# A change to a kernel

A Trainium2 kernel in Tile. Each change is traced through the code before it is run; then its result is given, and at the end why.

## The inputs

From the reference program:

~~~python
D_MODEL = 1024
BATCH = 1
SEQ = 256
DEPTH = 2
MEM_LEN = 256
POOL_WIDTH = 512
POOL_GROUPS = 4
POOL_WINDOWS = (2, 4, 8, 16)
POOL_GROUP_DIM = POOL_WIDTH // POOL_GROUPS
SGU_WIDTH = 512
SGU_GROUPS = 4
SGU_GROUP_DIM = SGU_WIDTH // SGU_GROUPS
CHUNK = 128
IN_COLS = POOL_WIDTH + 2 * SGU_WIDTH + 2 * D_MODEL
XATTN_HEADS = 4
XATTN_HEAD_DIM = D_MODEL // XATTN_HEADS
D_FF = 2816
N_EXPERTS = 8
TOP_K = 2
D_FF_EXPERT = 3584
N_DENSE = (DEPTH + 1) // 2
N_MOE = DEPTH // 2
EPS = 1e-6
kernel_name = "hybrid_pool_sgu_xattn_moe_trunk"
_drawn_inputs = setup_inputs
def setup_inputs(seed: int = 0) -> dict:
    key = jax.random.key(seed)
    ks = jax.random.split(key, 32)
    f32 = jnp.float32
    def nrm(k, shape, scale):
        return jax.random.normal(k, shape, f32) * scale
    def gain(k, shape):
        return 1.0 + 0.02 * jax.random.normal(k, shape, f32)
    return {
        "x": nrm(ks[0], (BATCH, SEQ, D_MODEL), 1.0),
        "mem": nrm(ks[1], (BATCH, MEM_LEN, D_MODEL), 1.0),
        "norm_mem": gain(ks[2], (D_MODEL,)),
        "norm_mix": gain(ks[3], (DEPTH, D_MODEL)),
        "w_in": nrm(ks[4], (DEPTH, D_MODEL, IN_COLS), D_MODEL ** -0.5),
        "pool_mix": nrm(ks[5], (DEPTH, POOL_GROUPS, POOL_GROUP_DIM, POOL_GROUP_DIM), POOL_GROUP_DIM ** -0.5),
        "pool_scale": 1.0 + 0.1 * jax.random.normal(ks[6], (DEPTH, POOL_WIDTH), f32),
        "sgu_ln_g": gain(ks[7], (DEPTH, SGU_WIDTH)),
        "sgu_ln_b": nrm(ks[8], (DEPTH, SGU_WIDTH), 0.02),
        "w_spatial": nrm(ks[9], (DEPTH, SGU_GROUPS, CHUNK, CHUNK), CHUNK ** -0.5),
        "b_spatial": 1.0 + 0.1 * jax.random.normal(ks[10], (DEPTH, SGU_GROUPS, CHUNK), f32),
        "w_branch_a": nrm(ks[11], (DEPTH, POOL_WIDTH, D_MODEL), POOL_WIDTH ** -0.5),
        "w_branch_b": nrm(ks[12], (DEPTH, SGU_WIDTH, D_MODEL), SGU_WIDTH ** -0.5),
        "w_out": nrm(ks[13], (DEPTH, D_MODEL, D_MODEL), D_MODEL ** -0.5),
        "norm_xattn": gain(ks[14], (DEPTH, D_MODEL)),
        "w_xq": nrm(ks[15], (DEPTH, D_MODEL, D_MODEL), D_MODEL ** -0.5),
        "w_xkv": nrm(ks[16], (DEPTH, D_MODEL, 2 * D_MODEL), D_MODEL ** -0.5),
        "w_xo": nrm(ks[17], (DEPTH, D_MODEL, D_MODEL), D_MODEL ** -0.5),
        "norm_ffn": gain(ks[18], (DEPTH, D_MODEL)),
        "w_ff_gu": nrm(ks[19], (N_DENSE, D_MODEL, 2 * D_FF), D_MODEL ** -0.5),
        "w_ff_down": nrm(ks[20], (N_DENSE, D_FF, D_MODEL), D_FF ** -0.5),
        "w_router": nrm(ks[21], (N_MOE, D_MODEL, N_EXPERTS), D_MODEL ** -0.5),
        "w_moe_gu": nrm(ks[22], (N_MOE, N_EXPERTS, D_MODEL, 2 * D_FF_EXPERT), D_MODEL ** -0.5),
        "w_moe_down": nrm(ks[23], (N_MOE, N_EXPERTS, D_FF_EXPERT, D_MODEL), D_FF_EXPERT ** -0.5),
        "norm_final": gain(ks[24], (D_MODEL,)),
    }
def setup_inputs(seed=0):
    import zlib
    import numpy as np
    out = dict(_drawn_inputs(seed))
    spreads = {}
    factors = {'norm_mem': 4.905,
     'sgu_ln_g': 4.553,
     'sgu_ln_b': 4.648,
     'norm_xattn': 8.0,
     'norm_final': 8.166,
     'norm_ffn': 2.996}
    for name, (base, spread) in spreads.items():
        noise = np.random.default_rng([zlib.crc32(name.encode()), seed]).standard_normal(out[name].shape)
        drawn = base * np.exp(spread * noise) if base else spread * noise
        out[name] = __import__('jax').numpy.asarray(drawn.astype(out[name].dtype))
    for name, factor in factors.items():
        out[name] = (out[name] * factor).astype(out[name].dtype)
    return out
~~~

## The kernel

This version passes the check below.

~~~python
from contextlib import ExitStack
import numpy as np
import concourse.bass as bass
import concourse.tile as tile
from concourse import mybir
from concourse.bass import ds
from concourse._compat import with_exitstack
F32 = mybir.dt.float32
F32R = mybir.dt.float32r
I32 = mybir.dt.int32
U32 = mybir.dt.uint32
AF = mybir.ActivationFunctionType
ALU = mybir.AluOpType
AX = mybir.AxisListType
PSUM = bass.MemoryType.PSUM
D = 1024
T = 256
NT = 2
KB = 8
DEPTH = 2
HEADS = 4
D_FF = 2816
NE = 8
D_FE = 3584
EPS = 1e-6
WINDOWS = (2, 4, 8, 16)
BIG = 4096.0
NJ = D_FF // 256
EJ = D_FE // 512
EC = 6 * EJ
C_B0 = 0
C_B1 = C_B0 + 512
C_OFF = C_B1 + 512
C_TRI = C_OFF + 64
C_IOTA = C_TRI + 128
C_END = C_IOTA + 128
S_WSP = 0
S_MIX = 512
S_END = 1024
V_SCALE = 0
V_BSP = 4
V_END = 8
WEIGHT_BUFS = {"raw": 8, "whi": 7, "wlo": 7}
ACT_BUFS = {"w4": 5, "w2": 9, "r8": 4, "sel": 2}
class Trunk:
    def __init__(self, ctx, tc, a, out):
        self.tc, self.nc, self.a, self.out = tc, tc.nc, a, out
        ep = ctx.enter_context
        self.cp = ep(tc.tile_pool(name="const", bufs=1))
        self.wp = Slots(ep(tc.tile_pool(name="weights", bufs=1)), WEIGHT_BUFS)
        self.ap = Slots(ep(tc.tile_pool(name="act", bufs=1)), ACT_BUFS)
        self.sp = ep(tc.tile_pool(name="small", bufs=4))
        self.pp = ep(tc.tile_pool(name="psum", bufs=8, space=PSUM))
        self.cst = self.cp.tile([128, C_END], F32, name="cst")
        self.x = [self.cp.tile([128, D], F32, name=f"x{t}") for t in range(NT)]
        self.nhalf = self.cp.tile([128, 1], F32, name="nhalf")
        self.ident = self.cp.tile([128, 128], F32, name="ident")
        self.scl = self.cp.tile([128, DEPTH * V_END], F32, name="scl")
        self.mem_r = [self.cp.tile([128, 1], F32, name=f"mem_r{t}") for t in range(NT)]
    def bank(self):
        return self.pp.tile([128, 512], F32, name="bank", tag="bank")
    def small(self, n, dt=F32):
        return self.sp.tile([128, n], dt, name=f"small{n}", tag=f"small{n}{dt}")
    def weights(self, src):
        nc = self.nc
        raw = self.wp.tile([128, 2048], F32, name="raw", tag="raw")
        nc.sync.dma_start(raw, src)
        res = []
        for h in range(2):
            r = raw[:, h * 1024:(h + 1) * 1024]
            hi = self.wp.tile([128, 2, 512], F32R, name="whi")
            lo = self.wp.tile([128, 2, 512], F32R, name="wlo")
            nc.scalar.activation(hi.rearrange("p a b -> p (a b)"), r, AF.Copy)
            nc.vector.tensor_tensor(lo.rearrange("p a b -> p (a b)"), r,
                                    hi.rearrange("p a b -> p (a b)").bitcast(F32),
                                    op=ALU.subtract)
            res.append((hi, lo))
        return res
    def mm3(self, ps, a, w, start, stop):
        mm = self.nc.tensor.matmul
        mm(ps, a[0], w[0], start=start, stop=False)
        mm(ps, a[0], w[1], start=False, stop=False)
        mm(ps, a[1], w[0], start=False, stop=stop)
    def split(self, hi, lo, src):
        self.nc.scalar.activation(hi, src, AF.Copy)
        self.nc.vector.tensor_tensor(lo, src, hi.bitcast(F32), op=ALU.subtract)
    def chunks(self, w, idx):
        res = []
        for i in idx:
            res += self.weights(w[i])
        return res
    def accumulate(self, ps, lhs, halves, k0=0, first=True, last=True):
        n = 2 * len(halves)
        for j in range(n):
            hi, lo = halves[j // 2]
            self.mm3(ps, lhs(k0 + j), (hi[:, j % 2], lo[:, j % 2]), first and j == 0, last and j == n - 1)
        return ps
    def block(self, lhs, w, i, nchunk, halves=()):
        halves = list(halves)
        def one(t):
            if not halves:
                halves.extend(self.chunks(w, range(i * nchunk, (i + 1) * nchunk)))
            return self.accumulate(self.bank(), lhs[t], halves)
        return [lambda: one(0), lambda: one(1)]
    def rstd(self, ms, r=None):
        v = self.small(1)
        self.nc.vector.tensor_scalar_add(v, ms, EPS)
        r = self.small(1) if r is None else r
        self.nc.gpsimd.tensor_tensor(r, v, self.nhalf, op=ALU.pow)
        return r
    def gain(self, pool, row):
        g = pool.tile([128, D], F32, name="gain", tag="w4")
        self.nc.sync.dma_start(g, bass.AP(tensor=row.tensor, offset=row.offset,
                                          ap=[[0, 128], [1, D]]))
        return g
    def rms(self, pool, x, g):
        nc = self.nc
        hn = pool.tile([128, D], F32, name="hn", tag="w4")
        ms = self.small(1)
        nc.scalar.activation(hn, x, AF.Square, scale=1.0 / 32.0, accum_out=ms)
        r = self.rstd(ms)
        nc.vector.scalar_tensor_tensor(hn, x, r, g, op0=ALU.mult, op1=ALU.mult)
        return hn
    def new_t(self, pool, tag="r8"):
        v = pool.tile([128, 2, KB, 128], F32R, name="tsplit", tag=tag)
        return v[:, 0], v[:, 1]
    def transpose_half(self, src, q, dst, scale=None):
        ps = self.bank()
        for i in range(4):
            k = 4 * q + i
            self.nc.tensor.transpose(ps[:, i * 128:(i + 1) * 128], src[:, k * 128:(k + 1) * 128], self.ident)
        h = dst[0][:, 4 * q:4 * q + 4].rearrange("p a b -> p (a b)")
        l = dst[1][:, 4 * q:4 * q + 4].rearrange("p a b -> p (a b)")
        if scale is None:
            self.split(h, l, ps)
        else:
            self.nc.scalar.activation(h, ps, AF.Copy, scale=scale)
            self.nc.vector.scalar_tensor_tensor(l, ps, scale, h.bitcast(F32), op0=ALU.mult, op1=ALU.subtract)
    def transposed(self, pool, src, tag="r8"):
        dst = self.new_t(pool, tag)
        for q in range(2):
            self.transpose_half(src, q, dst)
        return self.by_block(*dst)
    @staticmethod
    def by_block(hi, lo):
        return lambda k: (hi[:, k], lo[:, k])
    @staticmethod
    def by_cols(hi, lo, t):
        return lambda k: (hi[:, k, t * 128:(t + 1) * 128], lo[:, k, t * 128:(t + 1) * 128])
    def residual(self, ps, t, n):
        xs = self.x[t][:, n * 512:(n + 1) * 512]
        self.nc.vector.tensor_tensor(xs, xs, ps, op=ALU.add)
    def mixer_params(self, l):
        nc, a, P = self.nc, self.a, self.ap
        prm = P.tile([128, S_END], F32, name="prm", tag="w4")
        nc.sync.dma_start(prm, a["prm"][l])
        lnp = P.tile([128, 2, 512], F32, name="lnp", tag="w4")
        row = a["ln"][l]
        nc.sync.dma_start(lnp.rearrange("p a b -> p (a b)"),
                          bass.AP(tensor=row.tensor, offset=row.offset, ap=[[0, 128], [1, 1024]]))
        wsp = P.tile([128, 4, 128], F32, name="wsp", tag="w2")
        nc.gpsimd.affine_select(wsp, prm[:, S_WSP:S_WSP + 512].rearrange("p (g t) -> p g t", g=4),
                                pattern=[[0, 4], [1, 128]], compare_op=ALU.is_ge, fill=0.0,
                                base=0, channel_multiplier=-1)
        return prm, lnp, wsp
    def mixer(self, l, h, prm, lnp, wsp):
        nc, a, P = self.nc, self.a, self.ap
        w = a["w_in"][l]
        c = self.cst
        def act(ps, func, name, scale=1.0):
            s = P.tile([128, 512], F32, name=name, tag="w2")
            nc.scalar.activation(s, ps, func, scale=scale)
            return s
        p = [act(f(), AF.Copy, "p") for f in self.block(h, w, 0, 2)]
        ga = [[act(f(), AF.Tanh, "gate", 0.5) for f in self.block(h, w, 3, 2)]]
        pooled = []
        for q in range(2):
            ps = self.bank()
            for i in range(2):
                g = 2 * q + i
                cs = slice(g * 128, (g + 1) * 128)
                o = i * 256
                nc.tensor.matmul(ps[:, o:o + 128], p[0][:, cs],
                                 c[:, C_B0 + g * 128:C_B0 + (g + 1) * 128], start=True, stop=True)
                nc.tensor.matmul(ps[:, o + 128:o + 256], p[1][:, cs],
                                 c[:, C_B1 + g * 128:C_B1 + (g + 1) * 128], start=True, stop=False)
                nc.tensor.matmul(ps[:, o + 128:o + 144], p[0][:, cs],
                                 c[:, C_OFF + g * 16:C_OFF + (g + 1) * 16], start=False, stop=True)
            pooled.append(act(ps, AF.Copy, "pooled"))
        ga.append([act(f(), AF.Tanh, "gate", 0.5) for f in self.block(h, w, 4, 2)])
        asp = P.tile([128, 2, 4, T], F32R, name="asp", tag="r8")
        for q in range(2):
            ps = self.bank()
            for i in range(2):
                g = 2 * q + i
                nc.tensor.matmul(ps[:, i * 256:(i + 1) * 256],
                                 prm[:, S_MIX + g * 128:S_MIX + (g + 1) * 128],
                                 pooled[q][:, i * 256:(i + 1) * 256], start=True, stop=True)
            for i in range(2):
                g = 2 * q + i
                sc = self.scl[:, V_END * l + V_SCALE + g:V_END * l + V_SCALE + g + 1]
                pi = ps[:, i * 256:(i + 1) * 256]
                nc.scalar.activation(asp[:, 0, g], pi, AF.Copy, scale=sc)
                nc.vector.scalar_tensor_tensor(asp[:, 1, g], pi, sc, asp[:, 0, g].bitcast(F32),
                                               op0=ALU.mult, op1=ALU.subtract)
        us = [act(f(), AF.Gelu_apprx_tanh, "u") for f in self.block(h, w, 1, 2)]
        m = [P.tile([128, D], F32, name="m", tag="w4") for _ in range(NT)]
        av = [self.by_cols(asp[:, 0], asp[:, 1], t) for t in range(NT)]
        for n in range(2):
            for t, f in enumerate(self.block(av, a["w_branch_a"][l], n, 1)):
                nc.vector.scalar_tensor_tensor(m[t][:, n * 512:(n + 1) * 512], ga[n][t], 1.0, f(),
                                               op0=ALU.add, op1=ALU.mult)
        vn = []
        for f in self.block(h, w, 2, 2):
            v = act(f(), AF.Gelu_apprx_tanh, "vn")
            st = self.small(6)
            nc.vector.bn_stats(st, v)
            mv = self.small(2)
            nc.vector.bn_aggr(mv, st)
            r = self.rstd(mv[:, 1:2])
            nc.vector.tensor_scalar(v, v, mv[:, 0:1], r, op0=ALU.subtract, op1=ALU.mult)
            nc.vector.tensor_tensor(v, v, lnp[:, 0], op=ALU.mult)
            nc.vector.tensor_tensor(v, v, lnp[:, 1], op=ALU.add)
            vn.append(v)
        gb = [[act(f(), AF.Tanh, "gate", 0.5) for f in self.block(h, w, 5, 2)]]
        for t in range(NT):
            ps = self.bank()
            for g in range(4):
                cs = slice(g * 128, (g + 1) * 128)
                nc.tensor.matmul(ps[:, cs], wsp[:, g], vn[t][:, cs], start=True, stop=True)
            for g in range(4):
                cs = slice(g * 128, (g + 1) * 128)
                nc.vector.scalar_tensor_tensor(us[t][:, cs], ps[:, cs],
                                               self.scl[:, V_END * l + V_BSP + g:V_END * l + V_BSP + g + 1], us[t][:, cs],
                                               op0=ALU.add, op1=ALU.mult)
        last = self.block(h, w, 6, 2)
        gb.append([act(last[0](), AF.Tanh, "gate", 0.5)])
        ssp = P.tile([128, 2, 4, T], F32R, name="ssp", tag="r8")
        for t in range(NT):
            ps = self.bank()
            for g in range(4):
                cs = slice(g * 128, (g + 1) * 128)
                nc.tensor.transpose(ps[:, cs], us[t][:, cs], self.ident)
            tcs = slice(t * 128, (t + 1) * 128)
            self.split(ssp[:, 0, :, tcs], ssp[:, 1, :, tcs], ps.rearrange("p (a b) -> p a b", a=4))
        gb[1].append(act(last[1](), AF.Tanh, "gate", 0.5))
        sv = [self.by_cols(ssp[:, 0], ssp[:, 1], t) for t in range(NT)]
        mt = []
        def turn(t, q):
            if q == 0:
                mt.append(self.new_t(P))
            self.transpose_half(m[t], q, mt[t], 0.5)
        for n in range(2):
            for t, f in enumerate(self.block(sv, a["w_branch_b"][l], n, 1)):
                ps = f()
                if n == 1:
                    turn(t, 0)
                nc.vector.scalar_tensor_tensor(gb[n][t], gb[n][t], 1.0, ps, op0=ALU.add, op1=ALU.mult)
                ms = m[t][:, n * 512:(n + 1) * 512]
                nc.vector.tensor_tensor(ms, ms, gb[n][t], op=ALU.add)
        out = self.out_proj(mt, a["w_out"][l])
        out(0, 0)
        turn(0, 1)
        out(1, 0)
        turn(1, 1)
        out(0, 1)
        out(1, 1)
    def out_proj(self, lhs, w):
        halves, ys = {}, {}
        def out(t, kh):
            for n in range(2):
                if (kh, n) not in halves:
                    halves[kh, n] = self.weights(w[2 * kh + n])
                if kh == 0:
                    ys[t, n] = self.bank()
                self.accumulate(ys[t, n], self.by_block(*lhs[t]), halves[kh, n], 4 * kh, kh == 0, kh == 1)
                if kh == 1:
                    self.residual(ys[t, n], t, n)
        return out
    def to_fp32_transposed(self, ps, dst, scale):
        s = self.ap.tile([128, 512], F32, name="td", tag="w2")
        self.nc.scalar.activation(s, ps, AF.Copy, scale=scale)
        pt = self.bank()
        for i in range(4):
            self.nc.tensor.transpose(pt[:, i * 128:(i + 1) * 128], s[:, i * 128:(i + 1) * 128], self.ident)
        self.nc.vector.tensor_copy(dst, pt.rearrange("p (a b) -> p a b", a=4))
    def keys(self, l, n, halves=()):
        def one(t, f):
            ps = f()
            if (n, t) == (0, 0):
                self.kt = self.wp.tile([128, KB, 256], F32, name="kt", tag="raw")
            self.to_fp32_transposed(ps, self.kt[:, 4 * n:4 * n + 4, t * 128:(t + 1) * 128], self.mem_r[t])
        fs = self.block(self.mem_t, self.a["w_xkv"][l], n, 2, halves)
        return [lambda: one(0, fs[0]), lambda: one(1, fs[1])]
    def values(self, l, n):
        def one(t, f):
            ps = f()
            if (n, t) == (0, 0):
                self.v = self.wp.tile([128, NT, D], F32, name="v", tag="raw")
            self.nc.scalar.activation(self.v[:, t, n * 512:(n + 1) * 512], ps, AF.Copy, scale=self.mem_r[t])
        fs = self.block(self.mem_t, self.a["w_xkv"][l], 2 + n, 2)
        return [lambda: one(0, fs[0]), lambda: one(1, fs[1])]
    def attend(self, q, hp, ot):
        nc, P = self.nc, self.ap
        s = P.tile([128, 512], F32, name="td", tag="w2")
        nc.scalar.activation(s, q, AF.Copy)
        yield
        pt = self.bank()
        for i in range(4):
            nc.tensor.transpose(pt[:, i * 128:(i + 1) * 128], s[:, i * 128:(i + 1) * 128], self.ident)
        qt = P.tile([128, 4, 128], F32, name="qt", tag="w2")
        nc.vector.tensor_copy(qt, pt.rearrange("p (a b) -> p a b", a=4))
        yield
        sc = self.bank()
        for i in range(2):
            for b in range(2):
                nc.tensor.matmul(sc[:, i * 256:(i + 1) * 256], qt[:, 2 * i + b],
                                 self.kt[:, 4 * hp + 2 * i + b], start=b == 0, stop=b == 1)
        mx = self.small(2)
        nc.vector.tensor_reduce(mx, sc.rearrange("p (i m) -> p i m", i=2), axis=AX.X, op=ALU.max)
        nm = self.small(2)
        nc.vector.tensor_scalar_mul(nm, mx, -1.0 / 16.0)
        pr = P.tile([128, 512], F32, name="pr", tag="w2")
        sm = self.small(2)
        for i in range(2):
            nc.scalar.activation(pr[:, i * 256:(i + 1) * 256], sc[:, i * 256:(i + 1) * 256], AF.Exp,
                                 bias=nm[:, i:i + 1], scale=1.0 / 16.0, accum_out=sm[:, i:i + 1])
        rc = self.small(2)
        nc.vector.reciprocal(rc, sm)
        for i in range(2):
            nc.vector.tensor_scalar_mul(pr[:, i * 256:(i + 1) * 256], pr[:, i * 256:(i + 1) * 256],
                                        rc[:, i:i + 1])
        yield
        pt = self.bank()
        for i in range(4):
            nc.tensor.transpose(pt[:, i * 128:(i + 1) * 128], pr[:, i * 128:(i + 1) * 128], self.ident)
        prt = P.tile([128, 4, 128], F32, name="prt", tag="w2")
        nc.vector.tensor_copy(prt, pt.rearrange("p (a b) -> p a b", a=4))
        yield
        po = self.bank()
        for i in range(2):
            for b in range(2):
                o = (2 * i + b) * 128
                for mb in range(2):
                    nc.tensor.matmul(po[:, o:o + 128], self.v[:, mb, hp * 512 + o:hp * 512 + o + 128],
                                     prt[:, 2 * i + mb], start=mb == 0, stop=mb == 1)
        self.split(ot[0][:, 4 * hp:4 * hp + 4].rearrange("p a b -> p (a b)"),
                   ot[1][:, 4 * hp:4 * hp + 4].rearrange("p a b -> p (a b)"), po)
        yield
    def attention(self, l, h, fill):
        a, P = self.a, self.ap
        fill = list(fill)
        ots = [None, None]
        ch = {}
        def start(hp, t, f):
            ps = f()
            if ots[t] is None:
                ots[t] = self.new_t(P)
            ch[hp, t] = self.attend(ps, hp, ots[t])
            next(ch[hp, t])
        def step(*which):
            for c in which:
                next(ch[c])
        def filler():
            if fill:
                fill.pop(0)()
        q0 = self.block(h, a["w_xq"][l], 0, 2)
        q1 = self.block(h, a["w_xq"][l], 1, 2)
        out = self.out_proj(ots, a["w_xo"][l])
        start(0, 0, q0[0])
        start(0, 1, q0[1])
        step((0, 0))
        start(1, 0, q1[0])
        step((0, 0), (0, 1))
        start(1, 1, q1[1])
        step((0, 1), (0, 0), (1, 0))
        filler()
        step((0, 1), (1, 0), (1, 1))
        filler()
        while len(fill) > 1:
            filler()
        step((0, 0), (1, 1))
        filler()
        step((0, 1), (1, 0))
        out(0, 0)
        step((1, 1))
        out(1, 0)
        step((1, 0), (1, 1))
        out(0, 1)
        return lambda: out(1, 1)
    def gate(self, pool, g, u, n):
        s = pool.tile([128, n * 128], F32, name="sg", tag="w2")
        self.nc.scalar.activation(s, g, AF.Silu)
        self.nc.vector.tensor_tensor(s, s, u, op=ALU.mult)
        return s
    def turn(self, pool, s, n):
        ps = self.bank()
        for i in range(n):
            self.nc.tensor.transpose(ps[:, i * 128:(i + 1) * 128], s[:, i * 128:(i + 1) * 128], self.ident)
        hi = pool.tile([128, n, 128], F32R, name="hghi", tag="w2")
        lo = pool.tile([128, n, 128], F32R, name="hglo", tag="w2")
        self.split(hi.rearrange("p a b -> p (a b)"), lo.rearrange("p a b -> p (a b)"), ps[:, :n * 128])
        return hi, lo
    def dense_ffn(self, l, h):
        a, P = self.a, self.ap
        y = [[self.bank() for _ in range(2)] for _ in range(NT)]
        def down(j, hg):
            halves = self.weights(a["w_ff_down"][l // 2][j])
            for t in range(NT):
                for i, (hi, lo) in enumerate(halves):
                    for n in range(2):
                        self.mm3(y[t][n], (hg[t][0][:, i], hg[t][1][:, i]), (hi[:, n], lo[:, n]),
                                 j == 0 and i == 0, j == NJ - 1 and i == 1)
                if j == NJ - 1:
                    for n in range(2):
                        self.residual(y[t][n], t, n)
        prev = None
        for j in range(NJ):
            sg = []
            for f in self.block(h, a["w_ff_gu"][l // 2], j, 2):
                ps = f()
                sg.append(self.gate(P, ps[:, :256], ps[:, 256:], 2))
            if prev is not None:
                down(j - 1, prev)
            prev = [self.turn(P, s, 2) for s in sg]
        down(NJ - 1, prev)
    def moe(self, l, last):
        nc, tc, a, P = self.nc, self.tc, self.a, self.ap
        li = l // 2
        c = self.cst
        w_moe = a["w_moe"][li]
        tri = c[:, C_TRI:C_TRI + 128]
        iota = c[:, C_IOTA:C_IOTA + 128]
        wr = P.tile([128, KB * NE], F32, name="wr")
        nc.sync.dma_start(wr, a["w_router"][li])
        ones = P.tile([128, 128], F32, name="ones")
        nc.vector.memset(ones, 1.0)
        g = self.gain(P, a["norm_ffn"][l])
        xs = [P.tile([128, D], F32, name="xs", tag="w4") for _ in range(NT)]
        htd = [P.tile([128, 2, D], F32R, name="htd", tag="r8") for _ in range(NT)]
        rs = [None, None]
        def scaled(t):
            for n in range(2):
                cs = slice(n * 512, (n + 1) * 512)
                nc.vector.tensor_tensor(xs[t][:, cs], self.x[t][:, cs], g[:, cs], op=ALU.mult)
            ms = self.small(1)
            nc.scalar.activation(htd[t][:, 0], self.x[t], AF.Square, scale=1.0 / 32.0, accum_out=ms)
            rs[t] = self.rstd(ms, P.tile([128, 1], F32, name=f"rs{t}"))
            nc.scalar.activation(htd[t][:, 0], xs[t], AF.Copy, scale=rs[t])
        scaled(0)
        last()
        scaled(1)
        lg = P.tile([128, NT, NE], F32, name="lg")
        for t in range(NT):
            ht = P.tile([128, KB, 128], F32, name="ht", tag="w4")
            for q in range(2):
                ps = self.bank()
                for i in range(4):
                    k = 4 * q + i
                    nc.tensor.transpose(ps[:, i * 128:(i + 1) * 128], xs[t][:, k * 128:(k + 1) * 128], self.ident)
                hq = ht[:, 4 * q:4 * q + 4].rearrange("p a b -> p (a b)")
                if q == 0:
                    nc.scalar.activation(hq, ps, AF.Copy)
                else:
                    nc.vector.tensor_copy(hq, ps)
            ps = self.bank()
            for k in range(KB):
                nc.tensor.matmul(ps[:, :NE], ht[:, k], wr[:, k * NE:(k + 1) * NE], start=k == 0, stop=k == KB - 1)
            nc.vector.tensor_scalar_mul(lg[:, t], ps[:, :NE], rs[t])
        mx = P.tile([128, NT, NE], F32, name="mx")
        ix = P.tile([128, NT, NE], U32, name="ix")
        for t in range(NT):
            nc.vector.max(mx[:, t], lg[:, t])
            nc.vector.max_index(ix[:, t], mx[:, t], lg[:, t])
        fx = P.tile([128, NT, NE], F32, name="fx")
        nc.vector.tensor_copy(fx, ix)
        oh = P.tile([128, NT, 2, NE], F32, name="oh")
        nc.vector.tensor_tensor(oh, iota[:, None, None, :NE].to_broadcast([128, NT, 2, NE]),
                                fx[:, :, 0:2, None].to_broadcast([128, NT, 2, NE]), op=ALU.is_equal)
        mask = P.tile([128, NT, NE], F32, name="mask")
        nc.vector.tensor_tensor(mask, oh[:, :, 0], oh[:, :, 1], op=ALU.add)
        ps = self.bank()
        nc.tensor.matmul(ps[:, 0:NE], tri, mask[:, 0], start=True, stop=True)
        nc.tensor.matmul(ps[:, NE:2 * NE], tri, mask[:, 1], start=True, stop=False)
        nc.tensor.matmul(ps[:, NE:2 * NE], ones, mask[:, 0], start=False, stop=True)
        nc.tensor.matmul(ps[:, 2 * NE:3 * NE], ones, mask[:, 0], start=True, stop=False)
        nc.tensor.matmul(ps[:, 2 * NE:3 * NE], ones, mask[:, 1], start=False, stop=True)
        pos = P.tile([128, NT, NE], F32, name="pos")
        nc.vector.tensor_scalar(pos, mask, -BIG, BIG, op0=ALU.mult, op1=ALU.add)
        nc.vector.tensor_tensor(pos, pos, ps[:, :NT * NE].rearrange("p (t e) -> p t e", t=NT), op=ALU.add)
        for t in range(NT):
            nc.vector.scalar_tensor_tensor(htd[t][:, 1], xs[t], rs[t], htd[t][:, 0].bitcast(F32),
                                           op0=ALU.mult, op1=ALU.subtract)
        most = self.small(1)
        nc.vector.tensor_reduce(most, ps[:, 2 * NE:3 * NE], axis=AX.X, op=ALU.max)
        count = P.tile([128, 1], I32, name="count")
        nc.vector.tensor_copy(count, most)
        gt = P.tile([128, NT, 2], F32, name="gt")
        nc.vector.tensor_tensor(gt, mx[:, :, 0:2], mx[:, :, 0:1].to_broadcast([128, NT, 2]), op=ALU.subtract)
        nc.scalar.activation(gt, gt, AF.Exp)
        sm = self.small(NT)
        nc.vector.tensor_reduce(sm, gt, axis=AX.X, op=ALU.add)
        nc.vector.reciprocal(sm, sm)
        nc.vector.tensor_tensor(gt, gt, sm[:, :, None].to_broadcast([128, NT, 2]), op=ALU.mult)
        nc.vector.tensor_tensor(oh, oh, gt[:, :, :, None].to_broadcast([128, NT, 2, NE]), op=ALU.mult)
        comb = P.tile([128, NT, NE], F32, name="comb")
        nc.vector.tensor_tensor(comb, oh[:, :, 0], oh[:, :, 1], op=ALU.add)
        def choose(pcol):
            sel = []
            for t in range(NT):
                s = P.tile([128, 128], F32R, name="sel")
                nc.vector.tensor_scalar(s, iota, pcol[t], None, op0=ALU.is_equal)
                sel.append(s)
            return sel
        def slots(sel, ccol):
            ps = self.bank()
            st = P.tile([128, T], F32R, name="selt", tag="w2")
            for t in range(NT):
                nc.tensor.transpose(ps[:, t * 128:(t + 1) * 128], sel[t].bitcast(F32), self.ident)
            for t in range(NT):
                nc.tensor.matmul(ps[:, 256:257], sel[t].bitcast(F32), ccol[t], start=t == 0, stop=t == 1)
            nc.vector.tensor_copy(st, ps[:, :T])
            cs = self.small(1)
            nc.vector.tensor_copy(cs, ps[:, 256:257])
            return st, cs
        def gather(sel):
            xg = P.tile([128, 2, KB, 128], F32R, name="xg", tag="r8")
            for v in range(2):
                for q in range(2):
                    ps = self.bank()
                    for i in range(4):
                        k = 4 * q + i
                        for t in range(NT):
                            nc.tensor.matmul(ps[:, i * 128:(i + 1) * 128], htd[t][:, v, k * 128:(k + 1) * 128],
                                             sel[t], start=t == 0, stop=t == 1)
                    dst = xg[:, v, 4 * q:4 * q + 4].rearrange("p a b -> p (a b)")
                    if v == 0:
                        nc.scalar.activation(dst, ps, AF.Copy)
                    else:
                        nc.vector.tensor_copy(dst, ps)
            return self.by_block(xg[:, 0], xg[:, 1])
        def up(src, j, xg):
            g = self.accumulate(self.bank(), xg, self.weights(src(6 * j)) + self.weights(src(6 * j + 1)))
            u = self.accumulate(self.bank(), xg, self.weights(src(6 * j + 2)) + self.weights(src(6 * j + 3)))
            return self.gate(P, g, u, 4)
        def down(src, j, hg, y):
            halves = self.weights(src(6 * j + 4)) + self.weights(src(6 * j + 5))
            for i, (hi, lo) in enumerate(halves):
                for n in range(2):
                    self.mm3(y[n], (hg[0][:, i], hg[1][:, i]), (hi[:, n], lo[:, n]),
                             j == 0 and i == 0, j == EJ - 1 and i == 3)
        def scatter(y, st, cs):
            ys = []
            for n in range(2):
                hi = P.tile([128, 512], F32R, name="yhi", tag="w2")
                lo = P.tile([128, 512], F32R, name="ylo", tag="w2")
                nc.scalar.activation(hi, y[n], AF.Copy, scale=cs)
                nc.vector.scalar_tensor_tensor(lo, y[n], cs, hi.bitcast(F32), op0=ALU.mult, op1=ALU.subtract)
                ys.append((hi, lo))
            for t in range(NT):
                for n in range(2):
                    ps = self.bank()
                    for v in range(2):
                        nc.tensor.matmul(ps, st[:, t * 128:(t + 1) * 128], ys[n][v], start=v == 0, stop=v == 1)
                    self.residual(ps, t, n)
        def prepare(e):
            sel = choose([pos[:, t, e:e + 1] for t in range(NT)])
            return (gather(sel), *slots(sel, [comb[:, t, e:e + 1] for t in range(NT)]))
        cur = prepare(0)
        late = []
        for e in range(NE):
            xg, st, cs = cur
            src = lambda i, e=e: w_moe[e * EC + i]
            y = None
            for j in range(EJ):
                sg = up(src, j, xg)
                for f in late:
                    f()
                hg = self.turn(P, sg, 4)
                if j == 0:
                    y = [self.bank() for _ in range(2)]
                if j == 4 and e + 1 < NE:
                    cur = prepare(e + 1)
                late = [lambda src=src, j=j, hg=hg, y=y: down(src, j, hg, y)]
            late.append(lambda y=y, st=st, cs=cs: scatter(y, st, cs))
        for f in late:
            f()
        n = nc.values_load(count[0:1, 0:1], min_val=0, max_val=T)
        with tc.If(n > 128):
            with tc.For_i(0, NE, 1) as e:
                pc, cc = [], []
                for t in range(NT):
                    p1 = self.small(1)
                    nc.vector.tensor_copy(p1, pos[:, t, ds(e, 1)])
                    nc.vector.tensor_scalar_add(p1, p1, -128.0)
                    c1 = self.small(1)
                    nc.vector.tensor_copy(c1, comb[:, t, ds(e, 1)])
                    pc.append(p1)
                    cc.append(c1)
                sel = choose(pc)
                st, cs = slots(sel, cc)
                xg = gather(sel)
                y = [self.bank() for _ in range(2)]
                src = lambda i: w_moe[ds(e * EC + i, 1)].rearrange("a p c -> p (a c)")
                for j in range(EJ):
                    down(src, j, self.turn(P, up(src, j, xg), 4), y)
                scatter(y, st, cs)
    def run(self):
        nc = self.nc
        nc.vector.memset(self.nhalf, -0.5)
        self.layers()
        g = self.gain(self.ap, self.a["norm_final"])
        for t in range(NT):
            y = self.rms(self.ap, self.x[t], g)
            nc.sync.dma_start(self.out[t * 128:(t + 1) * 128], y)
    def load(self):
        nc, a, P = self.nc, self.a, self.ap
        nc.sync.dma_start(self.ident, a["ident"])
        g = self.gain(P, a["norm_mem"])
        ms = [P.tile([128, D], F32, name="mem", tag="w4") for _ in range(NT)]
        nc.sync.dma_start(ms[0], a["mem"][:128])
        w = a["w_xkv"][0]
        halves = self.weights(w[0])
        nc.sync.dma_start(ms[1], a["mem"][128:])
        halves += self.weights(w[1])
        self.mem_t = []
        for t in range(NT):
            hn = P.tile([128, D], F32, name="hn", tag="w4")
            nc.vector.tensor_tensor(hn, ms[t], g, op=ALU.mult)
            self.mem_t.append(self.transposed(self.wp, hn, "raw"))
            v = self.small(1)
            nc.scalar.activation(ms[t], ms[t], AF.Square, scale=1.0 / 32.0, accum_out=v)
            self.rstd(v, self.mem_r[t])
        for t in range(NT):
            nc.sync.dma_start(self.x[t], a["x"][t * 128:(t + 1) * 128])
        return halves
    def normed(self, row, fill):
        g = self.gain(self.ap, row)
        hn = [self.rms(self.ap, x, g) for x in self.x]
        res = []
        for t in range(NT):
            if fill:
                fill[t]()
            res.append(self.transposed(self.ap, hn[t]))
        return res
    def layers(self):
        nc, a = self.nc, self.a
        halves = self.load()
        k = {(l, n): self.keys(l, n) for l in range(DEPTH) for n in range(2)}
        v = {(l, n): self.values(l, n) for l in range(DEPTH) for n in range(2)}
        k[0, 0] = self.keys(0, 0, halves)
        h = self.normed(a["norm_mix"][0], k[0, 0])
        nc.sync.dma_start(self.cst, a["cst"])
        nc.sync.dma_start(self.scl, a["scl"])
        self.mixer(0, h, *self.mixer_params(0))
        h = self.normed(a["norm_xattn"][0], k[0, 1])
        self.attention(0, h, v[0, 0] + v[0, 1])()
        h = self.normed(a["norm_ffn"][0], k[1, 0])
        self.dense_ffn(0, h)
        h = self.normed(a["norm_mix"][1], k[1, 1])
        self.mixer(1, h, *self.mixer_params(1))
        h = self.normed(a["norm_xattn"][1], v[1, 0])
        self.moe(1, self.attention(1, h, v[1, 1]))
class Slots:
    def __init__(self, pool, bufs):
        self.pool, self.bufs = pool, bufs
    def tile(self, shape, dt, name=None, tag=None):
        return self.pool.tile(shape, dt, name=name, tag=tag or name, bufs=self.bufs.get(tag or name, 1))
@with_exitstack
def trunk_kernel(ctx: ExitStack, tc: tile.TileContext, a, out: bass.AP):
    Trunk(ctx, tc, a, out).run()
def _moving(w):
    k, n = w.shape
    return w.reshape(k // 512, 4, 128, n // 512, 512).transpose(3, 0, 2, 1, 4).reshape(-1, 128, 2048)
def _moving_k(w):
    k, n = w.shape
    return w.reshape(k // 512, 4, 128, n // 512, 512).transpose(0, 3, 2, 1, 4).reshape(-1, 128, 2048)
def _rows(w):
    return w.reshape(w.shape[0] // 256, 2, 128, D).transpose(0, 2, 1, 3).reshape(-1, 128, 2048)
def _constants():
    c = np.zeros((128, C_END), np.float32)
    t = np.arange(T)
    for g, w in enumerate(WINDOWS):
        lag = t[None, :] - t[:, None]
        band = np.where((lag >= 0) & (lag < w), np.float32(1.0) / np.minimum(t + 1, w).astype(np.float32)[None, :],
                        np.float32(0.0))
        band = (band - np.eye(T)).astype(np.float32)
        c[:, C_B0 + g * 128:C_B0 + (g + 1) * 128] = band[:128, :128]
        c[:, C_B1 + g * 128:C_B1 + (g + 1) * 128] = band[128:, 128:]
        c[:, C_OFF + g * 16:C_OFF + (g + 1) * 16] = band[:128, 128:144]
    c[:, C_TRI:C_TRI + 128] = np.triu(np.ones((128, 128)), 1)
    c[:, C_IOTA:C_IOTA + 128] = np.arange(128)
    return c
def _layout(i):
    i = {k: np.asarray(v) for k, v in i.items()}
    r = {"x": i["x"][0], "mem": i["mem"][0], "cst": _constants(),
         "ident": np.eye(128, dtype=np.float32)}
    for n in ("norm_mem", "norm_final"):
        r[n] = i[n]
    for n in ("norm_mix", "norm_xattn", "norm_ffn"):
        r[n] = i[n]
    for n in ("w_in", "w_branch_a", "w_branch_b", "w_xq", "w_xkv"):
        r[n] = np.stack([_moving(w) for w in i[n]])
    for n in ("w_out", "w_xo"):
        r[n] = np.stack([_moving_k(w) for w in i[n]])
    r["w_ff_gu"] = np.stack([_moving(w.reshape(D, 2, NJ, 256).transpose(0, 2, 1, 3).reshape(D, -1))
                             for w in i["w_ff_gu"]])
    r["w_ff_down"] = np.stack([_rows(w) for w in i["w_ff_down"]])
    moe = []
    for gu, dn in zip(i["w_moe_gu"], i["w_moe_down"]):
        m = np.empty((NE, EJ, 6, 128, 2048), gu.dtype)
        for e in range(NE):
            m[e, :, 0:2] = _moving(gu[e][:, :D_FE]).reshape(EJ, 2, 128, 2048)
            m[e, :, 2:4] = _moving(gu[e][:, D_FE:]).reshape(EJ, 2, 128, 2048)
            m[e, :, 4:6] = _rows(dn[e]).reshape(EJ, 2, 128, 2048)
        moe.append(m.reshape(NE * EC, 128, 2048))
    r["w_moe"] = np.stack(moe)
    r["w_router"] = np.stack([w.reshape(KB, 128, NE).transpose(1, 0, 2).reshape(128, KB * NE) for w in i["w_router"]])
    r["ln"] = np.stack([i["sgu_ln_g"], i["sgu_ln_b"]], axis=1).reshape(DEPTH, 1024)
    prm = np.empty((DEPTH, 128, S_END), np.float32)
    prm[:, :, S_WSP:S_WSP + 512] = i["w_spatial"].transpose(0, 3, 1, 2).reshape(DEPTH, 128, 512)
    prm[:, :, S_MIX:S_MIX + 512] = i["pool_mix"].transpose(0, 2, 1, 3).reshape(DEPTH, 128, 512)
    r["prm"] = prm
    scl = np.empty((128, DEPTH, V_END), np.float32)
    scl[:, :, V_SCALE:V_SCALE + 4] = i["pool_scale"].reshape(DEPTH, 4, 128).transpose(2, 0, 1)
    scl[:, :, V_BSP:V_BSP + 4] = i["b_spatial"].transpose(2, 0, 1)
    r["scl"] = scl.reshape(128, DEPTH * V_END)
    return {k: np.ascontiguousarray(v) for k, v in r.items()}
def kernel(**inputs):
    import concourse.bacc as bacc
    from concourse.bass_utils import run_bass_kernel_spmd
    nc = bacc.Bacc("TRN2", target_bir_lowering=False, num_devices=1)
    arrays, aps = {}, {}
    for name, arr in _layout(inputs).items():
        arrays[f"in_{name}"] = arr
        aps[name] = nc.dram_tensor(f"in_{name}", arr.shape, mybir.dt.from_np(arr.dtype), kind="ExternalInput").ap()
    out = nc.dram_tensor("out", (T, D), F32, kind="ExternalOutput").ap()
    with tile.TileContext(nc) as tc:
        trunk_kernel(tc, aps, out)
    r = run_bass_kernel_spmd(nc, [arrays], core_ids=[0])
    return r.results[0]["out"].reshape(1, T, D)
~~~

## The check

Each version is built for the chip and then run in the instruction-level simulator with its race detector on. The run must end, and the outputs must be finite and agree with the reference within bounds. A version can fail by a data race, a semaphore race, a deadlock, NaN or inf, wrong values, a read of memory that it has not written, or a refusal by the build. The simulator fills memory that was never written with NaN and refuses most reads of bytes that still belong to an earlier tile. Tile gives a tile its slot at its first write; tiles of one tag take their slots in the order in which the code first writes them, while other ready work may be reordered; a deadlock over slots is found when the kernel is built.

## Change 1, to the kernel above

~~~diff
--- before.py
+++ after.py
@@ -37,11 +37,12 @@
 S_WSP = 0
 S_MIX = 512
 S_END = 1024
+S_LN = S_END
 V_SCALE = 0
 V_BSP = 4
 V_END = 8
-WEIGHT_BUFS = {"raw": 8, "whi": 7, "wlo": 7}
-ACT_BUFS = {"w4": 5, "w2": 9, "r8": 4, "sel": 2}
+WEIGHT_BUFS = {"raw": 9, "whi": 7, "wlo": 7}
+ACT_BUFS = {"w4": 3, "w2": 9, "r8": 4, "sel": 2}
 class Trunk:
     def __init__(self, ctx, tc, a, out):
         self.tc, self.nc, self.a, self.out = tc, tc.nc, a, out
@@ -152,18 +153,17 @@
         self.nc.vector.tensor_tensor(xs, xs, ps, op=ALU.add)
     def mixer_params(self, l):
         nc, a, P = self.nc, self.a, self.ap
-        prm = P.tile([128, S_END], F32, name="prm", tag="w4")
-        nc.sync.dma_start(prm, a["prm"][l])
-        lnp = P.tile([128, 2, 512], F32, name="lnp", tag="w4")
+        prm = self.wp.tile([128, 2048], F32, name="prm", tag="raw")
+        nc.sync.dma_start(prm[:, :S_END], a["prm"][l])
         row = a["ln"][l]
-        nc.sync.dma_start(lnp.rearrange("p a b -> p (a b)"),
+        nc.sync.dma_start(prm[:, S_END:],
                           bass.AP(tensor=row.tensor, offset=row.offset, ap=[[0, 128], [1, 1024]]))
         wsp = P.tile([128, 4, 128], F32, name="wsp", tag="w2")
         nc.gpsimd.affine_select(wsp, prm[:, S_WSP:S_WSP + 512].rearrange("p (g t) -> p g t", g=4),
                                 pattern=[[0, 4], [1, 128]], compare_op=ALU.is_ge, fill=0.0,
                                 base=0, channel_multiplier=-1)
-        return prm, lnp, wsp
-    def mixer(self, l, h, prm, lnp, wsp):
+        return prm, wsp
+    def mixer(self, l, h, prm, wsp):
         nc, a, P = self.nc, self.a, self.ap
         w = a["w_in"][l]
         c = self.cst
@@ -204,7 +204,8 @@
                 nc.vector.scalar_tensor_tensor(asp[:, 1, g], pi, sc, asp[:, 0, g].bitcast(F32),
                                                op0=ALU.mult, op1=ALU.subtract)
         us = [act(f(), AF.Gelu_apprx_tanh, "u") for f in self.block(h, w, 1, 2)]
-        m = [P.tile([128, D], F32, name="m", tag="w4") for _ in range(NT)]
+        m2 = self.wp.tile([128, NT, D], F32, name="m", tag="raw")
+        m = [m2[:, t] for t in range(NT)]
         av = [self.by_cols(asp[:, 0], asp[:, 1], t) for t in range(NT)]
         for n in range(2):
             for t, f in enumerate(self.block(av, a["w_branch_a"][l], n, 1)):
@@ -219,8 +220,8 @@
             nc.vector.bn_aggr(mv, st)
             r = self.rstd(mv[:, 1:2])
             nc.vector.tensor_scalar(v, v, mv[:, 0:1], r, op0=ALU.subtract, op1=ALU.mult)
-            nc.vector.tensor_tensor(v, v, lnp[:, 0], op=ALU.mult)
-            nc.vector.tensor_tensor(v, v, lnp[:, 1], op=ALU.add)
+            nc.vector.tensor_tensor(v, v, prm[:, S_LN:S_LN + 512], op=ALU.mult)
+            nc.vector.tensor_tensor(v, v, prm[:, S_LN + 512:S_LN + 1024], op=ALU.add)
             vn.append(v)
         gb = [[act(f(), AF.Tanh, "gate", 0.5) for f in self.block(h, w, 5, 2)]]
         for t in range(NT):
@@ -431,8 +432,11 @@
         w_moe = a["w_moe"][li]
         tri = c[:, C_TRI:C_TRI + 128]
         iota = c[:, C_IOTA:C_IOTA + 128]
-        wr = P.tile([128, KB * NE], F32, name="wr")
-        nc.sync.dma_start(wr, a["w_router"][li])
+        wr = P.tile([128, KB, NE], F32, name="wr")
+        nc.sync.dma_start(wr.rearrange("p k e -> p (k e)"), a["w_router"][li])
+        wrs = P.tile([128, KB, 2, NE], F32R, name="wrs")
+        nc.scalar.activation(wrs[:, :, 0], wr, AF.Copy)
+        nc.vector.tensor_tensor(wrs[:, :, 1], wr, wrs[:, :, 0].bitcast(F32), op=ALU.subtract)
         ones = P.tile([128, 128], F32, name="ones")
         nc.vector.memset(ones, 1.0)
         g = self.gain(P, a["norm_ffn"][l])
@@ -451,22 +455,25 @@
         last()
         scaled(1)
         lg = P.tile([128, NT, NE], F32, name="lg")
-        for t in range(NT):
-            ht = P.tile([128, KB, 128], F32, name="ht", tag="w4")
-            for q in range(2):
-                ps = self.bank()
-                for i in range(4):
-                    k = 4 * q + i
-                    nc.tensor.transpose(ps[:, i * 128:(i + 1) * 128], xs[t][:, k * 128:(k + 1) * 128], self.ident)
-                hq = ht[:, 4 * q:4 * q + 4].rearrange("p a b -> p (a b)")
-                if q == 0:
-                    nc.scalar.activation(hq, ps, AF.Copy)
-                else:
-                    nc.vector.tensor_copy(hq, ps)
+        def logits(t):
             ps = self.bank()
             for k in range(KB):
-                nc.tensor.matmul(ps[:, :NE], ht[:, k], wr[:, k * NE:(k + 1) * NE], start=k == 0, stop=k == KB - 1)
-            nc.vector.tensor_scalar_mul(lg[:, t], ps[:, :NE], rs[t])
+                for v in range(2):
+                    nc.tensor.matmul(ps[:, :2 * NE], hT[t](k)[v], wrs[:, k].rearrange("p v e -> p (v e)"),
+                                     start=k == 0 and v == 0, stop=k == KB - 1 and v == 1)
+            lo = self.small(NE)
+            nc.vector.tensor_scalar_mul(lo, ps[:, NE:2 * NE], rs[t])
+            nc.vector.scalar_tensor_tensor(lg[:, t], ps[:, :NE], rs[t], lo, op0=ALU.mult, op1=ALU.add)
+        w0 = self.weights(w_moe[0])
+        w1 = self.weights(w_moe[1])
+        gb = [self.bank() for _ in range(NT)]
+        hT = [self.transposed(P, xs[0])]
+        self.accumulate(gb[0], hT[0], w0, 0, True, False)
+        hT.append(self.transposed(P, xs[1]))
+        logits(0)
+        self.accumulate(gb[0], hT[0], w1, 4, False, True)
+        logits(1)
+        self.accumulate(gb[1], hT[1], w0 + w1)
         mx = P.tile([128, NT, NE], F32, name="mx")
         ix = P.tile([128, NT, NE], U32, name="ix")
         for t in range(NT):
@@ -539,8 +546,9 @@
                     else:
                         nc.vector.tensor_copy(dst, ps)
             return self.by_block(xg[:, 0], xg[:, 1])
-        def up(src, j, xg):
-            g = self.accumulate(self.bank(), xg, self.weights(src(6 * j)) + self.weights(src(6 * j + 1)))
+        def up(src, j, xg, g=None):
+            if g is None:
+                g = self.accumulate(self.bank(), xg, self.weights(src(6 * j)) + self.weights(src(6 * j + 1)))
             u = self.accumulate(self.bank(), xg, self.weights(src(6 * j + 2)) + self.weights(src(6 * j + 3)))
             return self.gate(P, g, u, 4)
         def down(src, j, hg, y):
@@ -566,14 +574,27 @@
         def prepare(e):
             sel = choose([pos[:, t, e:e + 1] for t in range(NT)])
             return (gather(sel), *slots(sel, [comb[:, t, e:e + 1] for t in range(NT)]))
-        cur = prepare(0)
+        gates = []
+        for t in range(NT):
+            hi = P.tile([128, 512], F32R, name="ghi", tag="w2")
+            lo = P.tile([128, 512], F32R, name="glo", tag="w2")
+            nc.scalar.activation(hi, gb[t], AF.Copy, scale=rs[t])
+            nc.vector.scalar_tensor_tensor(lo, gb[t], rs[t], hi.bitcast(F32), op0=ALU.mult, op1=ALU.subtract)
+            gates.append((hi, lo))
+        first = self.bank()
+        sel = choose([pos[:, t, 0:1] for t in range(NT)])
+        xg = gather(sel)
+        for t in range(NT):
+            for v in range(2):
+                nc.tensor.matmul(first, sel[t], gates[t][v], start=t == 0 and v == 0, stop=t == 1 and v == 1)
+        cur = (xg, *slots(sel, [comb[:, t, 0:1] for t in range(NT)]))
         late = []
         for e in range(NE):
             xg, st, cs = cur
             src = lambda i, e=e: w_moe[e * EC + i]
             y = None
             for j in range(EJ):
-                sg = up(src, j, xg)
+                sg = up(src, j, xg, first if (e, j) == (0, 0) else None)
                 for f in late:
                     f()
                 hg = self.turn(P, sg, 4)
~~~

### Trace

1. The hunks in order.
   - Constants: `S_LN = S_END` is new. Tag "raw" goes from 8 to 9 slots and tag "w4" from 5 to 3.
   - `mixer_params`: `prm` becomes a 2048-column tile of tag "raw" in the weights pool. The `lnp` row lands in its columns 1024 to 2047, and `lnp` is gone.
   - `mixer`: the signature changes. The two `m` tiles become one "raw" tile `m2`. The gain and bias reads move to `prm[:, S_LN:...]`.
   - `moe` head: `wr` is reshaped to [128, 8, 8], and the F32R pair `wrs` is new.
   - Logits: the `ht` tiles (tag "w4") go. `hT` comes from `transposed` (tag "r8"), and the first gate product goes into the two banks `gb`.
   - `up`: optional argument `g`.
   - Expert 0: `gates` (four "w2" tiles), bank `first`, and `cur` built by hand.

2. Space. Sums in bytes per partition, padded to 32.
   - The weights pool is 9 × 8192 = 73728, plus 14 × 4096 = 57344, giving 131072.
   - The act pool has w4 3 × 4096 = 12288, w2 18432, r8 32768 and sel 1024, giving 64512.
   - Its single tiles are wr 256, wrs 512, ones 512, rs 64, lg/mx/ix/fx 256, oh 128, mask/pos/comb 192, and count and gt 64, giving 1984.
   - The small pool has four tags (1, 2, 6, 8), each 4 × 32, giving 512.
   - Constants are 5376 + 8192 + 512 + 32 + 64 + 64 = 14240.
   - The total is 212320. The Trainium skill's SBUF page leaves about 208 KiB, which is 212992. By this sum it fits, a few hundred bytes under.

3. The w4 count falls by two, so every place with that tag must be walked. Three sites in the mixer and moe code lost w4 tiles (`prm`, `lnp`, `m`, `ht`). Which code still asks for more than three at once?
   - `normed`: `g`, then `hn` for x0 and x1. That is three, and each `hn` frees after its transposes.
   - `moe`: `g`, `xs[0]`, `xs[1]`. Three, with `ht` gone.
   - `run` tail: `g`, `y`, `y`. Three.
   - `load`, which the diff does not touch, remains.

4. `load` by hand, with three w4 slots. Its first writes of that tag, in code order, are:
   - `g = self.gain(P, a["norm_mem"])`, whose DMA takes slot 0.
   - `nc.sync.dma_start(ms[0], a["mem"][:128])` takes slot 1.
   - `nc.sync.dma_start(ms[1], a["mem"][128:])` takes slot 2.
   - At t = 0, `hn = P.tile([128, D], F32, name="hn", tag="w4")`, first written by `nc.vector.tensor_tensor(hn, ms[t], g, op=ALU.mult)`. It needs a fourth slot.

   All four go through `Slots.tile`, which passes `bufs=self.bufs.get(tag or name, 1)`, that is 3.

5. Can any of the three slots come free before that multiply?
   - `g` is read by the multiply at t = 0 and again at t = 1, so its release follows both.
   - `ms[0]` is read by this same multiply. Its later Square, `nc.scalar.activation(ms[t], ms[t], AF.Square, ...)`, also overwrites it in place after that read.
   - `ms[1]` is read by the multiply at t = 1, which writes the second `hn`. That tile comes after the first `hn` in the tag's order.

   So each holder's release depends on an instruction that cannot run until `hn` at t = 0 has a slot, and that slot needs one of these releases. With the former five slots, `g`, `ms[0]`, `ms[1]` and both `hn` fit together exactly. Now the cycle is closed.

6. Could reordering save it? `ms[1]` is first written before `hn`, both by the code's order and by the rule that tiles of a tag are first written in code order, so `hn` cannot go ahead of it. The weight loads between use tags "raw", "whi" and "wlo" and release nothing of w4. No w4 tile exists before `load`, which `layers` calls first. The cycle holds on every schedule.

7. The remaining places, briefly.
   - `prm` columns 0 to 1023 and 1024 to 2047 are each written by a DMA before `affine_select` and the layer-norm reads. `S_LN` is 1024, so gain and bias fall at 1024 and 1536, matching the row's order.
   - Raw slots: two `mem_t`, `kt`, `prm` and `m2` make five held at most in a mixer, leaving four for streaming weights.

8. Logits. `hT[t](k)[v]` is [128, 128] F32R against 16 columns of `wrs`, so hi and lo accumulate in columns 0:8 and 8:16. Both are scaled by `rs[t]` and added. `xs` is unscaled, which makes that scale right. At k = 0, v = 0 only the start flag is set.

9. Gate banks. `gb[0]` takes `w0` with k0 = 0 and first true, then `w1` with k0 = 4 and last true; each covers four blocks, so all eight are used. The work between them goes to other banks. The r8 tag holds `htd` twice and `hT` twice, four in all, and `gather`'s tile waits on `hT[0]`, whose last readers precede it. The whi tag holds four of seven. The product order `sel[t]` with `gates[t][v]` gives rows of slots, as `up` expects. No fault is seen here.

10. Weighing. The moe and mixer rewrites trace cleanly, and space fits narrowly. The one fault found is certain: `load` needs a fourth w4 tile while `g`, `ms[0]` and `ms[1]` hold all three slots and wait on its writer. It lies in the first code that is built, ahead of everything else. The forecast is a deadlock over slots, found when the kernel is built.

Verdict before the run: it deadlocks (chance of passing: 3 in 100).

### Result

The version deadlocked.

~~~text
DeadlockException: Deadlock detected!
Tile hn_106 (needed by I-107, InstTensorTensor from kernel.py::650) is waiting for a slot of tag 'w4' of pool 'act' (bufs=3); all of that tag's slots are held by gain_80, mem_82, mem_83.
If the tiles on a line above must be live at the same time, raise bufs= for their tag or give some of them another tag.
  line 759, in kernel: with tile.TileContext(nc) as tc:
~~~

## Trying a fix

Steps 4 and 5 of the trace found this fault. The message's `gain_80`, `mem_82` and `mem_83` are `g`, `ms[0]` and `ms[1]`, filling all three slots (`bufs=3`), and `hn_106`, written by I-107, is the first `hn` of `load`. A repair can remove one w4 demand there without adding space.

~~~diff
--- before.py
+++ after.py
@@ -639,5 +639,6 @@
         nc.sync.dma_start(self.ident, a["ident"])
         g = self.gain(P, a["norm_mem"])
-        ms = [P.tile([128, D], F32, name="mem", tag="w4") for _ in range(NT)]
+        mem2 = self.wp.tile([128, NT, D], F32, name="mem", tag="raw")
+        ms = [mem2[:, t] for t in range(NT)]
         nc.sync.dma_start(ms[0], a["mem"][:128])
         w = a["w_xkv"][0]
~~~

Both memory halves share one 8192-byte raw tile, as `m2` does, so w4 holds only `g` and two `hn` tiles, exactly three. In `load` the raw tag carries this tile, two weight chunks and two `mem_t` tiles, five of nine. The total stays at 212320 bytes, a few hundred below the limit. Steps 7 to 9 hold for the rest. The remaining risk is router accuracy with split F32R products, not yet reached by a run. Chance of passing: 86 in 100.

The patched version passed the check.

The pass confirms that moving both memory halves to one raw tile cures the slot cycle, and that the rest of change 1 builds within the space and agrees with the reference (the patched version was not run on a chip). It undoes no part of the change. It gives up one raw slot during `load`, held until the Square at t = 1. The printed code shows no other place to mend.

## Why change 1 failed

The rule is that a tile gets its slot at its first write, that first writes of a tag follow code order, and that a slot frees only after its tile's last access. The first two parts are in the stated check; the message's list of holders fits the third. Before change 1 the same `load` lines were protected by five w4 slots, enough for `g`, two `ms` and two `hn`.

On a chip. The build stops while the instructions are being ordered, so no program exists and nothing reaches a chip.

The trace in hindsight. Steps 4 to 6 decided it. The patched version's pass agrees with step 2 that the pools fit, without testing its exact sum, and with the raw, r8 and logits checks of steps 7 to 9.

To carry over. When a tag's slot count is lowered, list every routine that still takes tiles of that tag, including those the diff leaves untouched, and count the tiles that must be live together at each first write.
